# A change to a kernel

A Trainium2 kernel in Tile. Each change is traced through the code before it is run; then its result is given, and at the end why.

## The inputs

From the reference program:

~~~python
D_MODEL = 1024
BATCH = 1
SEQ = 512
DEPTH = 1
HG_WIDTH = D_MODEL // 2
HG_HEAD_DIM = 128
HG_HEADS = HG_WIDTH // HG_HEAD_DIM
ML_WIDTH = D_MODEL - HG_WIDTH
ML_V_DIM = 128
ML_HEADS = ML_WIDTH // ML_V_DIM
ML_QK_DIM = ML_V_DIM // 2
D_MIX = HG_WIDTH + ML_WIDTH
CONV_WIDTH = 4
D_FF = 2816
CHUNK = 64
EPS = 1e-6
SPLIT_SIZES = (HG_WIDTH, HG_WIDTH, HG_WIDTH, HG_WIDTH,
               ML_HEADS * ML_QK_DIM, ML_HEADS * ML_QK_DIM,
               ML_WIDTH, ML_WIDTH,
               ML_HEADS, ML_HEADS)
D_IN = 4 * HG_WIDTH + 2 * ML_HEADS * ML_QK_DIM + 2 * ML_WIDTH + 2 * ML_HEADS
kernel_name = "hymba_hgrn2_mlstm_macaron_sandwich"
_drawn_inputs = setup_inputs
def setup_inputs(seed: int = 0) -> dict:
    key = jax.random.key(seed)
    ks = jax.random.split(key, 16)
    nrm = jax.random.normal
    gate_bias = jnp.concatenate([
        0.1 * nrm(ks[8], (DEPTH, ML_HEADS)),
        jnp.linspace(3.0, 6.0, ML_HEADS)[None, :] + 0.1 * nrm(ks[9], (DEPTH, ML_HEADS))], axis=-1)
    return {
        "x": nrm(ks[0], (BATCH, SEQ, D_MODEL), jnp.float32),
        "norm_pre": 1.0 + 0.05 * nrm(ks[1], (DEPTH, 3, D_MODEL)),
        "norm_post": 1.0 + 0.05 * nrm(ks[2], (DEPTH, 3, D_MODEL)),
        "ffn1_w_in": nrm(ks[3], (DEPTH, D_MODEL, 2 * D_FF)) * D_MODEL ** -0.5,
        "ffn1_w_out": nrm(ks[4], (DEPTH, D_FF, D_MODEL)) * D_FF ** -0.5,
        "w_mix_in": nrm(ks[5], (DEPTH, D_MODEL, D_IN)) * D_MODEL ** -0.5,
        "conv_w": nrm(ks[6], (DEPTH, CONV_WIDTH, 2 * ML_HEADS * ML_QK_DIM)) * CONV_WIDTH ** -0.5,
        "conv_b": 0.02 * nrm(ks[7], (DEPTH, 2 * ML_HEADS * ML_QK_DIM)),
        "mlstm_gate_bias": gate_bias,
        "hgrn_lb_logits": 0.5 * nrm(ks[10], (DEPTH + 1, HG_WIDTH)),
        "hgrn_norm": 1.0 + 0.05 * nrm(ks[11], (DEPTH, HG_WIDTH)),
        "mlstm_norm": 1.0 + 0.05 * nrm(ks[12], (DEPTH, ML_WIDTH)),
        "w_mix_out": nrm(ks[13], (DEPTH, D_MIX, D_MODEL)) * D_MIX ** -0.5,
        "ffn2_w_in": nrm(ks[14], (DEPTH, D_MODEL, 2 * D_FF)) * D_MODEL ** -0.5,
        "ffn2_w_out": nrm(ks[15], (DEPTH, D_FF, D_MODEL)) * D_FF ** -0.5,
    }
def setup_inputs(seed=0):
    import zlib
    import numpy as np
    out = dict(_drawn_inputs(seed))
    spreads = {}
    factors = {'conv_b': 4.876}
    for name, (base, spread) in spreads.items():
        noise = np.random.default_rng([zlib.crc32(name.encode()), seed]).standard_normal(out[name].shape)
        drawn = base * np.exp(spread * noise) if base else spread * noise
        out[name] = __import__('jax').numpy.asarray(drawn.astype(out[name].dtype))
    for name, factor in factors.items():
        out[name] = (out[name] * factor).astype(out[name].dtype)
    return out
~~~

## The kernel

This version passes the check below. Parts that the changes do not touch are left out, as marked.

~~~python
from collections import deque
from contextlib import ExitStack, contextmanager
import concourse.bass as bass
import concourse.tile as tile
from concourse import mybir
from concourse.masks import make_identity
F32 = mybir.dt.float32
F32R = mybir.dt.float32r
AF = mybir.ActivationFunctionType
ALU = mybir.AluOpType
PSUM = bass.MemoryType.PSUM
P = 128
T = 512
D = 1024
FF = 2816
NT = T // P
# ... lines 17 to 19 left out
RAW, WBUF, PAD, LATE, NEXT, FRONT, STEP = 3, 4, 128, 112, 64, 96, 16
# ... lines 21 to 25 left out
NH = 4
W = 512
# ... lines 28 to 72 left out
LIES = {"any": (0, -16, -80, 48), "mix": (-16, 0, -80, 48), "out": (-80, 48, 0, -16)}
# ... lines 74 to 79 left out
        self.key, self.loads, self.rows, self.adds, self.dst, self.sums = key, loads, rows, adds, dst, sums
        self.reads = {key, *(k for pair in adds for k in pair)}
class Layer:
    def __init__(self, ctx, tc, aps):
# ... lines 84 to 86 left out
        pool = lambda name, **kw: ctx.enter_context(tc.tile_pool(name=name, bufs=1, **kw))
# ... lines 88 to 101 left out
        dram = ctx.enter_context(tc.tile_pool(name="sums", bufs=1, space=bass.MemoryType.DRAM))
        self.sums_of = {
            (f, h, k2): dram.tile([P, 4, QUARTER], F32, name=f"{f}sums{h}_{k2}")
            for f in ("f1", "f2") for h in range(2) for k2 in OUT[f][h] if k2 in QUARTERED[f][h]
        }
    def nm(self, s):
        self.uid += 1
        return f"{s}_{self.uid}"
    def ps(self):
        return self.psp.tile([P, 512], F32, tag="ps", bufs=8, name=self.nm("ps"))
    def col(self, n=1):
        return self.sp.tile([P, n], F32, tag=f"col{n}", bufs={1: 12}.get(n, 4), name=self.nm("col"))
    def gain(self, tag, row):
        g = self.cp.tile([P, D], F32, tag=tag, bufs=1, name=self.nm(tag))
        self.nc.sync.dma_start(g, row.broadcast_to([P, D]))
# ... lines 117 to 122 left out
        self.row = self.hf[:, 14:16, :].rearrange("p a t -> p (a t)")
# ... lines 124 to 126 left out
    def gain_row(self, row, h):
        v = slice(512 * h, 512 * h + 512)
        self.nc.sync.dma_start(self.row[0:1, v], row[:, v])
    def gain_pe(self):
        banks = []
        for h in range(2):
            banks.append(self.ps())
            self.nc.tensor.matmul(banks[h], self.ones, self.row[:, 512 * h : 512 * h + 512], start=True, stop=True)
        return banks
    def spin(self, n, x):
        for _ in range(n):
            self.nc.tensor.matmul(self.spare[:, :P], x, x, start=True, stop=True)
    def mm3(self, ps, sh, sl, mh, ml, start, stop, **kw):
        mm = self.nc.tensor.matmul
        mm(ps, sh, mh, start=start, stop=False, **kw)
        mm(ps, sh, ml, start=False, stop=False, **kw)
        mm(ps, sl, mh, start=False, stop=stop, **kw)
# ... lines 144 to 146 left out
    def weights(self, items):
# ... lines 148 to 159 left out
        for ld in order:
            ring = rings.setdefault(ld.ring, [])
            before = ring[-ld.depth] if len(ring) >= ld.depth else None
            at = -1 if before is None else users[before.key][-1]
            ats[ld] = max(at, users[ld.key][0] - ld.ahead, ats[ring[-1]] if ring else -1)
            ring.append(ld)
            if ld.group is not None:
                latest[ld.group] = max(latest.get(ld.group, -1), at)
# ... lines 168 to 190 left out
    def lie(self, kind):
        used = [o for _, o, _ in self.slot.values()]
        at = LIES[kind]
        first = 1 + (kind == "out")
        tries = [(n, d) for n in self.free for d in (at[:first] if n < 2 else at[first - 1 :: -1])]
        for n, d in tries + [(n, d) for d in at[first:] for n in self.free]:
# ... lines 197 to 199 left out
    def split(self):
# ... lines 201 to 203 left out
        _, a, b = raw.shape
# ... lines 205 to 220 left out
        if rows is None:
            nc.scalar.copy(hi, raw)
            yield
            self.low = nc.vector.tensor_tensor(lo, raw, hi.bitcast(F32), op=ALU.subtract)
        else:
            for j in range(a):
                nc.scalar.activation(hi[:, j], raw[:, j], AF.Copy, scale=rows[:, j : j + 1])
            yield
# ... lines 229 to 232 left out
        with self.behind(*self.hold):
            for out, other in it.adds:
                o, c = self.raw[out], self.raw[other]
                late = out[1] >= (HEAD if out[0] == "f1" else 1)
                added = (nc.vector if late else nc.gpsimd).tensor_tensor(o, o, c, op=ALU.add)
# ... lines 238 to 241 left out
        yield
# ... lines 243 to 251 left out
    def feed(self, most=WBUF):
        while self.items and self.alive + sum(not own for _, own in self.ready) < most:
            for _ in self.split():
# ... lines 255 to 265 left out
    def rpow(self, ss, a, b):
# ... lines 267 to 269 left out
        nc.gpsimd.tensor_scalar(m, ss, a, b, op0=ALU.mult, op1=ALU.add)
# ... lines 271 to 278 left out
    def two(self, dst, i, src):
        v = slice((i % 2) * P, (i % 2 + 1) * P)
# ... lines 281 to 285 left out
    def part(self, i, h, src):
        pv = self.turn(src, h)
        v = slice(i * P, (i + 1) * P)
        dst = self.xh[h][:, :, :, v]
        yield
        self.nc.scalar.copy(dst[:, 0], pv)
        yield
        self.nc.vector.tensor_tensor(dst[:, 1], pv, dst[:, 0].bitcast(F32), op=ALU.subtract)
        yield
        self.nc.scalar.copy(self.xf[h][:, :, v], pv)
        yield
    def sums(self, i, src):
        nc = self.nc
        v = slice((i % 2) * P, (i % 2 + 1) * P)
# ... lines 300 to 305 left out
        s1, s2, s3, s4 = self.left["e1"], self.sq[0], self.sq[2], self.sq[1]
        a21, two = self.left["e1"], self.left["e2"]
# ... lines 308 to 314 left out
        yield
# ... lines 316 to 319 left out
        yield
# ... lines 321 to 323 left out
        yield
# ... lines 325 to 327 left out
        yield
        hi(s4, p1)
        lo(s4, p1)
        yield
    def to_s(self, i, src):
        if i < 2:
            for h in range(2):
                g = self.part(i, h, src)
                for _ in range(3):
# ... lines 337 to 343 left out
    def rms(self, parts, scale=1.0, n=2):
# ... lines 345 to 347 left out
        for h in range(n):
            ss, m = self.col(), self.col()
            out = self.junk()[:, : parts[h].shape[1]]
            self.square = nc.scalar.activation(out, parts[h], AF.Square, accum_out=ss)
            nc.gpsimd.tensor_scalar(m, ss, s2 / D, b, op0=ALU.mult, op1=ALU.add)
            b = m
            yield
        r = self.col()
        self.pow = nc.gpsimd.tensor_tensor(r, b, self.nhalf[:, :1], op=ALU.pow)
        yield r
# ... lines 358 to 362 left out
    def root(self, i, turned=False):
        x = self.xs[:, i, :]
        parts = [x[:, :512], x[:, 512:]]
        *_, r = self.rms(parts[::-1] if turned else parts)
# ... lines 367 to 371 left out
    def scaled(self, i, g, r, xn, h):
        v = slice(512 * h, 512 * h + 512)
# ... lines 374 to 378 left out
        for ps, v in pieces:
# ... lines 380 to 383 left out
    def post1(self, i, y, parts, rms, pieces, g, out=None):
        nc = self.nc
        for ps, v in pieces:
# ... lines 387 to 393 left out
        for h, v in (late, (0, y)) if turned else ((0, y), late):
            x = self.xs[:, i, 512 * h : 512 * h + 512]
            with self.behind(*[added] * (turned and added is not None)):
                added = nc.vector.scalar_tensor_tensor(x, v, r, x, op0=ALU.mult, op1=ALU.add)
        self.added = [self.square, added]
    @contextmanager
    def behind(self, *instructions):
        with ExitStack() as stack:
            for i in instructions:
                stack.enter_context(self.tc.issue_after(i.ins))
            yield
    def last(self, mm, ys, pieces, g, after, trans, head, out=lambda i: ()):
# ... lines 406 to 418 left out
    def in_k(self, ps, w, k, hs):
        mm = self.nc.tensor.matmul
        for n, (a, b) in enumerate(((0, 0), (0, 1), (1, 0))):
            for m, (u0, u1) in enumerate(hs):
                mm(
                    ps[:, u0:u1], w[:, a, k, :], self.xop(k, b, u0, u1),
                    start=k + n + m == 0, stop=k == ND - 1 and n == 2, skip_group_check=True,
# ... lines 426 to 429 left out
        (w, ps), (a, b) = self.head[t], ((0, 0), (0, 1), (1, 0))[m]
# ... lines 431 to 453 left out
    def open_ffn(self, ctx, second=False):
        self.after_next, self.c22 = None, []
        self.second, self.filled = second, FILLED2 if second else FILLED
        hp = self.hpool = ctx.enter_context(self.tc.tile_pool(name=self.nm("hp"), bufs=1))
        self.hf = hp.tile([P, NF, T], F32, name=self.nm("hf"))
        self.xf = [self.hf[:, j : j + 2, :].rearrange("p a (b t) -> p (a b) t", t=HALF) for j in (NF - 4, NF - 2)]
        sq = [hp.tile([P, 2 * D + PAD], F32R, tag="s", bufs=3, name=self.nm("sq")) for _ in range(3)]
        self.sq = [self.both(self.place(t, LATE)) for t in sq]
        xq = [self.both(x) for x in self.xh]
        self.stay = [self.place(t, NEXT) for t in sq]
        self.left = {"p1": xq[0], "p2": xq[1], "p4": xq[3], "p5": xq[2], "p6": self.sq[0], "p7": self.sq[2], "p3": self.sq[1]}
# ... lines 465 to 467 left out
        self.hs, self.bank, self.later, self.u, self.had = deque(), {}, deque(), {}, set()
    def prod(self, p, t, feed=True):
# ... lines 470 to 475 left out
        ps = self.bank[into, t] = self.bank.get((into, t)) or self.ps()
        first = into == p and (t < self.filled or p not in ("p6", "p7"))
        wb = self.both(w)
        for n, (b, d) in enumerate(((0, 0), (0, 1), (1, 0))):
            for a in range(2):
                c, v = slice(HALF * a, HALF * (a + 1)), slice(P * a, P * (a + 1))
                for k in range(KH):
                    self.nc.tensor.matmul(
                        ps[:, c], wb[b][:, k, v], left[d][:, k, :],
                        start=first and a + n + k == 0, stop=n == 2 and k == KH - 1, skip_group_check=True,
# ... lines 486 to 488 left out
        self.had.add((p, t))
# ... lines 490 to 493 left out
    def after(self, p, t):
        had, bank, nc = self.had, self.bank, self.nc
# ... lines 496 to 522 left out
        elif p == "p6" and t < self.filled:
            u = self.u[t]
            tt(u, bank["p6", t], u, ALU.add)
# ... lines 526 to 532 left out
        elif p == "p7" and t < self.filled:
            tt(h1, self.two_by(bank["p7", t]), self.two_by(self.u[t]), ALU.add)
        elif p == "p7":
            nc.scalar.copy(h1, self.two_by(bank["p7", t]))
        elif p == "p3" and t < self.filled:
            c12 = bank["p6", t] = bank["p3", t]
            tt(c12, self.u[t], c12, ALU.add)
# ... lines 540 to 544 left out
    def holes(self):
        for _ in range(4):
            self.ps()
    def ffn_head(self, trans):
# ... lines 549 to 551 left out
        for _ in range(2):
# ... lines 553 to 576 left out
    def root_whole(self, i):
# ... lines 578 to 580 left out
        nc.scalar.activation(out, self.xs[:, i, :], AF.Square, accum_out=ss)
        nc.gpsimd.tensor_scalar(m, ss, 1.0 / D, EPS, op0=ALU.mult, op1=ALU.add)
        self.pow = nc.gpsimd.tensor_tensor(r, m, self.nhalf[:, :1], op=ALU.pow)
        return r
    def start(self, gpre):
# ... lines 586 to 588 left out
        v = [slice(512 * h, 512 * h + 512) for h in range(2)]
# ... lines 590 to 679 left out
    def full_split(self):
        for _ in self.split():
# ... lines 682 to 737 left out
    def h_sums(self, k2, stay):
# ... lines 739 to 745 left out
        tt(v[:, 1, 0], v[:, 0, 0], a[:, 1, 0], ALU.add)
        tt(v[:, :, 1], a[:, :, 1], v[:, 1:2, 0].broadcast_to([P, 2, 2, P]), ALU.subtract)
# ... lines 748 to 753 left out
    def sums_ahead(self, f, h, k2, early=False):
# ... lines 755 to 761 left out
        yield
        for a, b, v in ((0, 2, q[:, 0, :1].broadcast_to([P, 2, QUARTER])), (2, 3, to[:, :1]), (3, 4, to[:, 2:3])):
            with self.behind(*([self.selected] if f == "f2" else [])):
                nc.gpsimd.dma_start(to[:, a:b], v, accum_op=ALU.add)
            yield
# ... lines 767 to 772 left out
    def make_sums(self):
        n = min(3, len(self.begun))
        self.making += [self.begun.popleft() for _ in range(n)]
# ... lines 776 to 778 left out
    def ffn_out(self, gpost_row, scale, after, trans, head):
# ... lines 780 to 806 left out
        def plain(C, w, h, i, v, begin):
            hi, lo = ([t[:, kk * 512 : (kk + 1) * 512] if len(t.shape) == 2 else t[:, kk] for kk in range(2)] for t in h)
            c = i // 2
            out = C[i % 2][v][:, QUARTER * c : QUARTER * (c + 1)]
            for kk in range(2):
                for n, (a, b) in enumerate(((hi, 0), (hi, 1), (lo, 0))):
                    mm(
                        out, a[kk][:, i * P : (i + 1) * P], w[:, b, kk, QUARTER * v : QUARTER * (v + 1)],
                        start=begin and c == kk == n == 0, stop=kk == 1 and n == 2, skip_group_check=True,
                    )
        def product(ps, A, B, begin):
            for c in range(2):
                for n, (a, b) in enumerate(((0, 0), (0, 1), (1, 0))):
                    mm(
                        ps[:, QUARTER * c : QUARTER * (c + 1)], A[a][:, c], B[b],
                        start=begin and c == n == 0, stop=n == 2, skip_group_check=True,
                    )
        def quartered(C, M, a, s, begin, early):
# ... lines 825 to 828 left out
            product(C[1][1], A(3), quarter(w, 3), False)
            product(C[1][0], S(3), quarter(w, 2), False)
            self.drop(w)
            v, at = self.pull(), (1, 0, 2, 3)
            if early:
                product(C[0][1], A(2), quarter(v, at[3]), False)
            product(M["p7"], S(0), quarter(v, at[0]), begin)
            product(M["p5"], S(1), quarter(v, at[1]), begin)
            product(M["p6"], S(2), quarter(v, at[2]), begin)
            if not early:
                product(C[0][1], A(2), quarter(v, at[3]), False)
            self.drop(v)
        def common(M, t):
# ... lines 842 to 844 left out
            tt(q, M["p6"], q, ALU.add)
# ... lines 846 to 848 left out
        def add(C, T, u):
            for v in range(2):
                tt(C[u][v], C[u][v], T[u, v], ALU.add)
        def pieces(C, i):
            c = slice(QUARTER * (i // 2), QUARTER * (i // 2 + 1))
            return [(C[i % 2][v][:, c], slice(QUARTER * v, QUARTER * (v + 1))) for v in range(2)]
# ... lines 855 to 859 left out
        for half in range(2):
            C = [[self.ps() for _ in range(2)] for _ in range(2)]
            M, T, left = None, None, len(QF[half])
            for m, k2 in enumerate(OF[half][: PAIRS - LF * half]):
                more(n + 2)
                h, sums = made.popleft()
                if sums:
# ... lines 867 to 869 left out
                    quartered(C, M, h, sums, begin, half and OF[1][m : m + 2] == list(TWICE)[::-1])
                    left -= 1
                    if left == 0:
                        T = common(M, [self.hf[:, j, :] for j in ROWS] if half else [self.st("c") for _ in range(4)])
                else:
                    w = self.pull()
                    more(len(seq) if half and m == PAIRS - LF - 1 else n + 3)
                    for i in (0, 2, 1, 3):
                        for v in range(2):
                            plain(C, w, h, i, v, m == 0)
                        if i > 1 and T and m == PAIRS - 1:
                            add(C, T, i % 2)
# ... lines 882 to 889 left out
            if half == 0:
                ys = [self.post0(pieces(C, i), g, scale) for i in range(NT)]
# ... lines 892 to 897 left out
        hs = [made.popleft()[0] for _ in range(LF)]
        if not self.second:
            self.copies_early()
        add(C, T, 1)
        def chunk(i):
# ... lines 903 to 905 left out
            for v, n in vn:
                plain(C, ws[n], hs[n], i, v, False)
                if v and i == NT - 1:
                    self.drop(ws[n])
                if v and n == LF - 1 and i == 0:
                    add(C, T, 0)
                if n == LF - 1:
                    yield 2 - v
        self.last(chunk, ys, lambda i: pieces(C, i), g, after, trans, head, lambda i: (self.hf[:, 4 + i, :],))
        self.holes()
    def fill(self, n):
        for _ in range(n):
# ... lines 918 to 926 left out
    def job_f(self, name, then):
        w, ps = self.pull(), self.ps()
        if name in ("conv0", "conv1", "conv2", "conv3"):
            self.make_sums()
        for k in range(ND):
            self.in_k(ps, w, k, [(0, HALF), (HALF, T)])
            if k < ND - 1:
                yield
        self.drop(w)
        then(ps)
        self.got.add(name)
        yield
# ... lines 939 to 941 left out
    def job_t(self, name, then):
        acc = [self.ps() for _ in range(NT)]
        for k2 in range(ND // 2):
# ... lines 945 to 947 left out
            for i in range(NT):
                for kk in range(2):
                    self.t_mm(acc[i], w, 2 * k2 + kk, kk, i)
                    if kk == 0:
                        yield
                if i == NT - 1:
                    self.drop(w)
                if k2 == ND // 2 - 1:
                    then(i, acc[i])
                    if i == NT - 1:
                        self.got.add(name)
                yield
# ... lines 960 to 977 left out
    def ffn_items(self, name, w_in, w_out):
# ... lines 979 to 983 left out
        for t in range(1 - second, PAIRS):
# ... lines 985 to 992 left out
            for at, o, i in ((("p5", t), "a", "d"), (("p6", t), "a", "c"), (v1, "a", "b"), (v3, "b", "d")):
                adds.setdefault(at, []).append(((name, t, o), (name, t, i)))
# ... lines 995 to 1032 left out
    def lower_bound(self):
        nc, mc = self.nc, self.cp
# ... lines 1035 to 1042 left out
        nc.vector.tensor_tensor(e1, e0, e1, op=ALU.add)
        nc.vector.reciprocal(e1, e1)
        self.lb = mc.tile([P, 4], F32, name="lb")
        nc.vector.tensor_tensor(self.lb, e0, e1, op=ALU.mult)
        self.oml = mc.tile([P, 4], F32, name="oml")
        nc.vector.tensor_scalar(self.oml, self.lb, -1.0, 1.0, op0=ALU.mult, op1=ALU.add)
    def small_params(self):
        nc = self.nc
        mc = self.cp
# ... lines 1052 to 1059 left out
        self.gb = mc.tile([36, 1], F32, name="gb")
# ... lines 1061 to 1065 left out
        self.tiny = mc.tile([P, 1], F32, name="tiny")
        self.one = mc.tile([P, 1], F32, name="one")
# ... lines 1068 to 1070 left out
    def masks(self, mc, mb):
# ... lines 1072 to 1087 left out
        self.sel = mc.tile([36, 6, P], F32R, name="selr")
# ... lines 1089 to 1097 left out
    def forget_gates(self, mb):
# ... lines 1099 to 1111 left out
        for p, f in enumerate(fs):
            for a in range(2):
                h = 2 * p + a
                nc.vector.tensor_scalar(
                    f[:, a], f[:, a], self.oml[:, h : h + 1], self.lb[:, h : h + 1], op0=ALU.mult, op1=ALU.add
                )
            kk = mb.tile([P, 2, T], F32, tag="kk", bufs=2, name=self.nm("kk"))
            nc.vector.tensor_scalar(kk, f, -1.0, 1.0, op0=ALU.mult, op1=ALU.add)
# ... lines 1120 to 1122 left out
        for p, f in enumerate(fs):
            G = mb.tile([P, 2, T], F32, tag="G", bufs=2, name=self.nm("G"))
            for a in range(2):
                for c in range(NT):
                    s = slice(c * P, (c + 1) * P)
                    nc.vector.tensor_tensor_scan(G[:, a, s], self.one.broadcast_to([P, P]), f[:, a, s], 0.0, op0=ALU.mult, op1=ALU.add)
# ... lines 1129 to 1132 left out
    def hgrn_decays(self, p):
# ... lines 1134 to 1146 left out
        nc.vector.tensor_tensor(chunks(d), end.broadcast_to([P, 8, P]), chunks(H), op=ALU.subtract)
# ... lines 1148 to 1160 left out
    def hgrn_level(self, p, n, ke):
# ... lines 1162 to 1168 left out
        if c > 1:
            el = self.st("el")
            el3 = el.rearrange("p (b c) -> p b c", c=c)
            ref = blk(G)[:, :, 0, c - 1 : c].broadcast_to([P, 512 // c, c])
# ... lines 1173 to 1176 left out
        else:
            nc.vector.tensor_scalar(qe3, blk(kk)[:, :, 1, :], -1.0, 1.0, op0=ALU.mult, op1=ALU.add)
        yield
# ... lines 1180 to 1182 left out
        yield
        sc = self.ps()
        if c == 1:
            nc.tensor.matmul(sc, self.one.broadcast_to([P, P]), qe, start=True, stop=True)
# ... lines 1187 to 1191 left out
        yield
        r = self.rows(c)
        so = self.sT[:, 8 * p : 8 * p + 8, :].rearrange("p n (b two c) -> p n b two c", two=2, c=c)[:, :, :, 1, :]
        mk = self.mask[:, n : n + 1, :].broadcast_to([P, 8, 64]).rearrange("p n (b c) -> p n b c", c=c)
        nc.vector.copy_predicated(so[:r], mk[:r], sc.rearrange("p (n b c) -> p n b c", n=8, c=c)[:r])
        yield
    def hgrn_levels(self, p, kes, per, then=lambda: None):
# ... lines 1199 to 1227 left out
    def hgrn_diag(self, p):
        nc = self.nc
        for a in range(2):
            sc = self.ps()
            for c in range(NT):
                s = slice(c * P, (c + 1) * P)
                nc.tensor.matmul(sc[:, s], self.kk[p][:, a, s], self.q[p][:, a, s], start=True, stop=True)
            h = 2 * p + a
            nc.vector.copy_predicated(
                self.sT[:, 4 * h : 4 * h + 4, :], self.eye[:, None, :].broadcast_to([P, NT, P]), sc.rearrange("p (n s) -> p n s", s=P)
            )
    def hgrn_states(self):
        nc = self.nc
        banks = [self.ps() for _ in range(NT - 1)]
        for c, ps in enumerate(banks):
            for h in range(NH):
# ... lines 1244 to 1246 left out
        for c, ps in enumerate(banks):
            if c == 0:
                nc.vector.tensor_copy(self.S[:, :, 0, :], ps.rearrange("p (h v) -> p h v", h=NH))
            else:
                for h in range(NH):
                    nc.vector.scalar_tensor_tensor(
                        self.S[:, h, c, :], self.S[:, h, c - 1, :], self.eend[:, 4 * h + c : 4 * h + c + 1],
                        ps[:, h * P : (h + 1) * P], op0=ALU.mult, op1=ALU.add,
                    )
            self.fill(2)
    def gate_weights(self, mc, mb):
# ... lines 1258 to 1267 left out
    def job_rows(self):
        ps = self.ps()[:100]
        self.make_sums()
        for k in range(ND):
            for n in range(2):
                for m in range(2):
                    v = slice(HALF * m, HALF * (m + 1))
                    self.nc.tensor.matmul(
                        ps[:, v], self.gw[:, k, :], self.xop(k, n, HALF * m, HALF * (m + 1)),
                        start=k + n + m == 0, stop=k == ND - 1 and n == 1, skip_group_check=True,
                    )
            if k % 2 == 1 and k < ND - 1:
                yield
        self.z = self.mb.tile([36, 2, T], F32, tag="tmp", bufs=1, name="z")
        self.nc.scalar.copy(self.z[:, 1], ps[64:100])
        self.nc.vector.scalar_tensor_tensor(self.z[:, 0], ps[0:36], self.gb, self.z[:, 1], op0=ALU.add, op1=ALU.add)
        self.got.add("rows")
        yield
    def gate_rows(self, mc):
# ... lines 1287 to 1294 left out
        self.fill(3)
        nc.vector.scalar_tensor_tensor(lf, x, 0.0, lf, op0=ALU.min, op1=ALU.subtract)
        nc.vector.tensor_tensor_scan(B, self.one[32:36].broadcast_to([4, T]), lf, 0.0, op0=ALU.mult, op1=ALU.add)
        nc.vector.tensor_copy(b, B)
        nc.vector.tensor_tensor(i, i, b, op=ALU.subtract)
        nc.vector.tensor_tensor_scan(M, i, i, 0.0, op0=ALU.max, op1=ALU.max)
        self.fill(3)
        nm = mc.tile([36, T], F32R, name="nm2")
        nc.gpsimd.memset(nm.bitcast(I32), 0)
        nc.vector.tensor_scalar(nm[0:4], M, -1.0, None, op0=ALU.mult)
        nc.vector.scalar_tensor_tensor(nm[32:36], M, -1.0, nm[0:4].bitcast(F32), op0=ALU.mult, op1=ALU.subtract)
        self.nm2 = nm
        nc.vector.tensor_tensor(b, b, M, op=ALU.add)
        nc.scalar.activation(b, b, AF.Exp, scale=-1.0)
        self.fill(1)
        def by_tokens():
            pt = self.ps()
            for c in range(NT):
                s = slice(c * P, (c + 1) * P)
                nc.tensor.transpose(pt[:, 4 * c : 4 * c + 4], i[:, s], self.ident[:4, :4])
                nc.tensor.transpose(pt[:, 16 + 4 * c : 20 + 4 * c], b[:, s], self.ident[:4, :4])
            self.aT = mc.tile([P, NT, NH], F32, name="aT")
            self.emT = mc.tile([P, NT, NH], F32, name="emT")
            nc.vector.tensor_copy(self.aT, pt[:, 0:16].rearrange("p (c h) -> p c h", c=NT))
            nc.vector.tensor_copy(self.emT, pt[:, 16:32].rearrange("p (c h) -> p c h", c=NT))
        return by_tokens
    def neg_m(self, n):
        ps = self.ps()
        mm = self.nc.tensor.matmul
        mm(ps, self.sel[:, n, :], self.nm2, start=True, stop=True)
        return ps
    def conv(self, n, ps):
        nc = self.nc
        x = self.st("cx")
        nc.scalar.copy(x, ps)
        tap = lambda j: self.prm[:, 4 * j + n : 4 * j + n + 1]
        y = self.qk[:, n, :]
        nc.vector.tensor_scalar(y, x, tap(3), self.prm[:, 16 + n : 17 + n], op0=ALU.mult, op1=ALU.add)
        for j in range(3):
            s = 3 - j
            nc.vector.scalar_tensor_tensor(y[:, s:], x[:, : T - s], tap(j), y[:, s:], op0=ALU.mult, op1=ALU.add)
    def mlstm_head(self, h):
        nc = self.nc
        nm = self.neg_m(h)
        nm4 = nm.rearrange("p (c t) -> p c t", c=NT)
        e = self.st("e")
        e4 = e.rearrange("p (c t) -> p c t", c=NT)
        nc.vector.tensor_tensor(e4, nm4, self.aT[:, :, h : h + 1].broadcast_to([P, NT, P]), op=ALU.add)
        nc.vector.tensor_copy(self.nend[:, h, :].rearrange("p (c o) -> p c o", o=1), nm4[:, :, P - 1 : P])
        nc.vector.tensor_scalar(e, e, 0.0, None, op0=ALU.min)
        nc.scalar.activation(e, e, AF.Exp)
        nc.gpsimd.affine_select(
            e4, e4, pattern=[[0, NT], [1, P]], compare_op=ALU.is_ge, fill=0.0, base=0, channel_multiplier=-1
        )
        yield
        o = 64 * (h % 2)
        sc = self.ps()
        for c in range(NT):
            s = slice(c * P, (c + 1) * P)
            nc.tensor.matmul(sc[:, s], self.qk[o : o + 64, 2 + h // 2, s], self.qk[o : o + 64, h // 2, s], start=True, stop=True)
            yield
        nc.vector.scalar_tensor_tensor(self.pT[:, h, :], sc, 0.125, e, op0=ALU.mult, op1=ALU.mult)
        yield
    def mlstm_scores(self, mc):
        nc = self.nc
        self.nend = mc.tile([P, NH, NT], F32, name="nend")
        self.pT = mc.tile([P, NH, T], F32, name="pT")
        H = [self.mlstm_head(h) for h in range(NH)]
        next(H[0])
        next(H[1])
        for h in range(0, NH, 2):
            self.fill(3)
            for g in H[h + 2 : h + 4]:
                next(g)
            self.fill(3)
            for _ in range(NT + 1):
                next(H[h])
                next(H[h + 1])
        w = mc.tile([P, NT, NH], F32, name="w")
        nc.vector.tensor_tensor(w, self.aT, self.nend.rearrange("p h c -> p c h"), op=ALU.add)
# ... lines 1375 to 1382 stand in the diff
            ns = self.st("ns")
            nc.scalar.copy(ns, nm)
            n4 = ns.rearrange("p (c t) -> p c t", c=NT)
            d = self.st("dq", 3 * P)
            nc.vector.tensor_tensor(
                d.rearrange("p (c t) -> p c t", c=3), n4[:, 1:, :], n4[:, :3, P - 1 : P].broadcast_to([P, 3, P]), op=ALU.subtract
            )
            nc.scalar.activation(d, d, AF.Exp)
            dc = self.col(2)
            nc.vector.tensor_tensor(
                dc.rearrange("p (c o) -> p c o", o=1), n4[:, 1:3, P - 1 : P], n4[:, 0:2, P - 1 : P], op=ALU.subtract
            )
            nc.scalar.activation(dc, dc, AF.Exp)
            dcs.append(dc)
            wp = self.col(8)[:, :6]
            nc.vector.tensor_copy(wp.rearrange("p (c a) -> p c a", a=2), w[:, :3, 2 * p : 2 * p + 2])
            pt = self.ps()
            for c in range(3):
                nc.tensor.transpose(pt[:, c * P : (c + 1) * P], self.qk[:, 2 + p, c * P : (c + 1) * P], self.ident)
            nc.vector.tensor_tensor(
                self.kw[:, p].rearrange("p c (a d) -> p (c a) d", a=2),
                pt[:, : 3 * P].rearrange("p (n d) -> p n d", d=64),
                wp[:, :, None].broadcast_to([P, 6, 64]),
                op=ALU.mult,
            )
            nc.vector.scalar_tensor_tensor(self.qdm[:, p, :], self.qk[:, p, P:], 0.125, d, op0=ALU.mult, op1=ALU.mult)
            self.fill(3)
        banks = {}
        for c in range(3):
            for p in range(2):
# ... lines 1413 to 1433 stand in the diff
        ph = self.ps()
        for h in range(NH):
            o = ph[:, h * P : (h + 1) * P]
            nc.tensor.matmul(o, self.sT[:, 4 * h + c, :], self.vh[:, c, h, :], start=True, stop=c == 0)
            if c:
                nc.tensor.matmul(o, self.qd[:, h, (c - 1) * P : c * P], self.S[:, h, c - 1, :], start=False, stop=True)
        sq = self.sp.tile([P, 512], F32, tag="junk", bufs=1, name=self.nm("sq"))
        nc.scalar.activation(sq, ph, AF.Square)
        yield
        ss = self.col(4)
        nc.vector.tensor_reduce(ss, sq.rearrange("p (h v) -> p h v", h=4), axis=mybir.AxisListType.X, op=ALU.add)
        f = self.rpow(ss, 1.0 / P, EPS)
        yield
        y = self.y[:, c, :W]
        for h in range(NH):
            v = slice(h * P, (h + 1) * P)
            nc.vector.scalar_tensor_tensor(y[:, v], ph[:, v], f[:, h : h + 1], y[:, v], op0=ALU.mult, op1=ALU.mult)
        yield
# ... lines 1452 to 1473 stand in the diff
        nc.vector.reciprocal(r, ab)
        nc.vector.tensor_tensor(ss, ss, r, op=ALU.mult)
        nc.vector.tensor_tensor(ss, ss, r, op=ALU.mult)
# ... lines 1477 to 1488 stand in the diff
        G = [make(c) for c in range(NT)]
        for s in range(NT + 2):
            for back in (2, 1, 0):
                if 0 <= s - back < NT:
                    next(G[s - back])
            self.fill(n)
    def mixer(self):
        nc, tc = self.nc, self.tc
        self.got, self.jobs = set(), deque()
        self.sums_due("f2", AHEAD, EARLY)
        with tc.tile_pool(name="ma", bufs=1) as ma:
            self.vh = ma.tile([P, NT, NH, P], F32, name="vh")
            self.vm = ma.tile([P, NT, NH, 129], F32, name="vm")
            self.qk = ma.tile([P, NT, T], F32, name="qk")
            self.sT = ma.tile([P, 16, P], F32, name="sT")
            self.qd = ma.tile([P, NH, 3 * P], F32, name="qd")
            self.kdt = ma.tile([P, NH, 3 * P], F32, name="kdt")
            self.S = self.kdt.rearrange("p h (c v) -> p h c v", v=P)
            self.eend = ma.tile([P, 16], F32, name="eend")
            with tc.tile_pool(name="mb", bufs=1) as mb:
                self.mb = mb
                kes = [mb.tile([P, 2, T], F32, name=f"ke{n}") for n in range(2)]
                self.q = [mb.tile([P, 2, T], F32, tag="q", bufs=2, name=f"q{p}") for p in range(2)]
                qps = {}
                for n in range(NH):
                    self.jobs.append(self.job_f(f"hq{n}", lambda ps, n=n: qps.__setitem__(n, ps)))
                for n in range(4):
                    self.jobs.append(self.job_f(f"conv{n}", lambda ps, n=n: self.conv(n, ps)))
                self.jobs.append(self.job_rows())
                self.jobs.append(self.job_t("hi", lambda i, ps: nc.scalar.copy(self.vh[:, i].rearrange("p h v -> p (h v)"), ps)))
                self.jobs.append(
                    self.job_t("mv", lambda i, ps: nc.scalar.copy(self.vm[:, i, :, :P], ps.rearrange("p (h v) -> p h v", h=NH)))
                )
                with tc.issue_after(self.pow.ins):
                    self.gate_weights(ma, mb)
                self.forget_gates(mb)
                for ke in kes:
                    nc.scalar.copy(ke, self.kk[0])
                with tc.issue_after(self.pow.ins):
                    nc.gpsimd.memset(self.sT, 0.0)
                    self.masks(ma, mb)
                    nc.gpsimd.memset(self.vm[:, :, :, P : P + 1], 1.0)
                self.until("hq3")
                for n in range(NH):
                    nc.scalar.activation(self.q[n // 2][:, n % 2], qps[n], AF.Silu)
                self.hgrn_levels(0, kes, FILL[0])
                self.until("rows")
                nc.scalar.activation(self.qk, self.qk, AF.Silu)
                self.hgrn_levels(1, kes, FILL[1], self.gate_rows(ma))
            with tc.tile_pool(name="mc", bufs=1) as mc:
                self.y = mc.tile([P, NT, D], F32, name="y")
                self.jobs.append(self.job_t("hg", lambda i, ps: nc.scalar.activation(self.y[:, i, :W], ps, AF.Silu)))
                self.until("hi")
                self.hgrn_states()
                self.mlstm_scores(mc)
                self.jobs.append(self.job_t("mo", self.gate_mo))
                self.chunks(self.mlstm_values, FILL[2])
                self.until("hg")
                self.chunks(self.hgrn_values, FILL[3])
                self.until("mo")
                for i in range(NT):
                    self.to_t(i, self.y[:, i], (0,))
                self.mix_out0()
    def gate_mo(self, i, ps):
        nc = self.nc
        g = self.st("mo")
        nc.scalar.activation(g, ps, AF.Sigmoid)
        y = self.y[:, i, W:]
        nc.vector.tensor_tensor(y, y, g, op=ALU.mult)
    def mix_out0(self):
        self.g = self.gain("gpost", self.norm_post[0][1:2, :])
        acc = [self.ps() for _ in range(NT)]
        self.ys = []
        for part in range(2):
            ws = [self.pull() for _ in range(2)]
            for i in range(NT):
                if part:
                    self.to_t(i, self.y[:, i], (1,))
                for n, w in enumerate(ws):
                    for kk in range(2):
                        self.t_mm(acc[i], w, 2 * (2 * part + n) + kk, kk, i)
                if part:
                    self.ys.append(self.post0([(acc[i], slice(0, 512))], self.g, 1.0))
            for w in ws:
                self.drop(w)
    def mix_out1(self, *then):
        acc = [self.ps() for _ in range(NT)]
        ws = [self.pull() for _ in range(4)]
        def mm4(i):
            for k2, w in enumerate(ws):
# ... lines 1579 to 1582 left out
                yield 3 - k2
        self.last(mm4, self.ys, lambda i: [(acc[i], slice(0, 512))], self.g, *then)
def layer(tc, aps):
    with ExitStack() as ctx:
# ... lines 1587 to 1595 left out
        def norm(i, row=None):
# ... lines 1597 to 1611 left out
        def store(i):
            for h in range(2):
                v = slice(512 * h, 512 * h + 512)
                nc.sync.dma_start(out[0, i * P : (i + 1) * P, v], L.xs[:, i, v])
        with ExitStack() as f1:
            L.open_ffn(f1)
            with tc.manual_schedule():
                first = L.start_loads()
                L.warm()
                for i in range(NT):
                    for h in range(2):
                        v = slice(512 * h, 512 * h + 512)
# ... lines 1624 to 1667 left out
~~~

## The check

Each version is built for the chip and then run in the instruction-level simulator with its race detector on. The run must end, and the outputs must be finite and agree with the reference within bounds. A version can fail by a data race, a semaphore race, a deadlock, NaN or inf, wrong values, a read of memory that it has not written, or a refusal by the build. The simulator fills memory that was never written with NaN and refuses most reads of bytes that still belong to an earlier tile. Tile gives a tile its slot at its first write; tiles of one tag take their slots in the order in which the code first writes them, while other ready work may be reordered; a deadlock over slots is found when the kernel is built. The race detector takes semaphore waits and drains, with what follows from them, as order. Queue order serves between TensorE's matmuls and transposes, except in the row-tile case below; on another engine it does not order a compute instruction's write after an earlier compute instruction's read, whatever the distance. It also counts as data races, when nothing orders them, two engines on one PSUM bank and 32-partition quadrant, reads included; two matmuls from different row tiles of one tiling mode into one bank and quadrant; and two Pool instructions in which different Q7 cores both read or both write the same 16 partitions, the cores being counted from each operand's start partition. A wait on an engine's compute instruction covers its earlier compute instructions. Most reads of SBUF or PSUM bytes last written under another tensor's name are refused, padding included.

## Change 1, to the kernel above

~~~diff
--- before.py
+++ after.py
@@ -1375,8 +1375,7 @@
         nc.scalar.activation(w, w, AF.Exp)
         self.qdm = mc.tile([P, 2, 3 * P], F32, name="qdm")
         self.kw = mc.tile([P, 2, 3, P], F32, name="kw")
-        self.C = mc.tile([P, 2, 3, 258], F32, name="C")
-        nc.gpsimd.memset(self.C, 0.0)
+        self.C = mc.tile([P, 2, 3, 129], F32, name="C")
         dcs = []
         for p in range(2):
             nm = self.neg_m(4 + p)
@@ -1413,21 +1412,19 @@
                 if c < 2:
                     for at in ((0, p), (1, p)) if c == 0 else ((2, p),):
                         ps = banks[at] = self.ps()
-                        nc.tensor.matmul(
-                            ps[:, :258], self.kw[:, p, at[0], :],
-                            self.vm[:, at[0], 2 * p : 2 * p + 2, :].rearrange("p a v -> p (a v)"), start=True, stop=True,
-                        )
+                        for a in range(2):
+                            r = slice(64 * a, 64 * a + 64)
+                            nc.tensor.matmul(
+                                ps[r, :129], self.kw[:, p, at[0], r], self.vm[:, at[0], 2 * p + a, :], start=True, stop=True
+                            )
             for p in range(2):
                 ps = banks[c, p]
-                for a in range(2):
-                    r = slice(64 * a, 64 * a + 64)
-                    v = slice(129 * a, 129 * a + 129)
-                    if c == 0:
-                        nc.vector.tensor_copy(self.C[r, p, 0, v], ps[r, v])
-                    else:
-                        nc.vector.scalar_tensor_tensor(
-                            self.C[r, p, c, v], self.C[r, p, c - 1, v], dcs[p][r, c - 1 : c], ps[r, v], op0=ALU.mult, op1=ALU.add
-                        )
+                if c == 0:
+                    nc.vector.tensor_copy(self.C[:, p, 0], ps[:, :129])
+                else:
+                    nc.vector.scalar_tensor_tensor(
+                        self.C[:, p, c], self.C[:, p, c - 1], dcs[p][:, c - 1 : c], ps[:, :129], op0=ALU.mult, op1=ALU.add
+                    )
             self.fill(2)
     def hgrn_values(self, c):
         nc = self.nc
@@ -1452,22 +1449,27 @@
     def mlstm_values(self, c):
         nc = self.nc
         s = slice(c * P, (c + 1) * P)
-        pm = []
-        for p in range(2):
-            ps = self.ps()
-            if c:
-                nc.tensor.matmul(ps[:, :258], self.qdm[:, p, (c - 1) * P : c * P], self.C[:, p, c - 1, :], start=True, stop=False)
-            for a in range(2):
-                o = ps[:, 129 * a : 129 * a + 129]
-                nc.tensor.matmul(o, self.pT[:, 2 * p + a, s], self.vm[:, c, 2 * p + a, :], start=c == 0, stop=c == 0 or a == 1)
-            pm.append(ps[:, :258].rearrange("p (a v) -> p a v", a=2))
+        banks = [self.ps() for _ in range(2)]
+        if c:
+            for h in range(NH):
+                r, o = slice(64 * (h % 2), 64 * (h % 2) + 64), banks[h % 2][:, 129 * (h // 2) : 129 * (h // 2) + 129]
+                nc.tensor.matmul(
+                    o, self.qdm[r, h // 2, (c - 1) * P : c * P], self.C[r, h // 2, c - 1, :], start=h < 2, stop=False, skip_group_check=True
+                )
+        for h in range(NH):
+            o = banks[h % 2][:, 129 * (h // 2) : 129 * (h // 2) + 129]
+            nc.tensor.matmul(
+                o, self.pT[:, h, s], self.vm[:, c, h, :], start=c == 0 and h < 2, stop=True, skip_group_check=True
+            )
+        pm = [ps[:, :258].rearrange("p (q v) -> p q v", q=2) for ps in banks]
         sq = self.sp.tile([P, 512], F32, tag="junk", bufs=1, name=self.nm("sq"))
         den, ab, ss, r = self.col(4), self.col(4), self.col(4), self.col(4)
-        for p in range(2):
-            nc.scalar.activation(sq[:, 256 * p : 256 * p + 256].rearrange("p (a v) -> p a v", a=2), pm[p][:, :, :P], AF.Square)
-        yield
-        for p in range(2):
-            nc.vector.tensor_copy(den[:, 2 * p : 2 * p + 2].rearrange("p (a o) -> p a o", o=1), pm[p][:, :, P : P + 1])
+        heads = lambda t, a: t.rearrange("p (q a v) -> p q a v", q=2, a=2)[:, :, a, :]
+        for a in range(2):
+            nc.scalar.activation(heads(sq, a), pm[a][:, :, :P], AF.Square)
+        yield
+        for a in range(2):
+            nc.vector.tensor_copy(heads(den, a), pm[a][:, :, P : P + 1])
         nc.vector.tensor_reduce(ss, sq.rearrange("p (h v) -> p h v", h=4), axis=mybir.AxisListType.X, op=ALU.add)
         nc.vector.scalar_tensor_tensor(ab, den, -1.0, den, op0=ALU.mult, op1=ALU.max)
         nc.vector.tensor_tensor(ab, ab, self.emT[:, c, :], op=ALU.max)
@@ -1477,12 +1479,9 @@
         f = self.rpow(ss, 1.0 / P, EPS)
         nc.gpsimd.tensor_tensor(f, f, r, op=ALU.mult)
         yield
-        for p in range(2):
+        for a in range(2):
             nc.vector.tensor_tensor(
-                self.y[:, c, W + 256 * p : W + 256 * p + 256].rearrange("p (a v) -> p a v", a=2),
-                pm[p][:, :, :P],
-                f[:, 2 * p : 2 * p + 2].rearrange("p (a o) -> p a o", o=1).broadcast_to([P, 2, P]),
-                op=ALU.mult,
+                heads(self.y[:, c, W:], a), pm[a][:, :, :P], heads(f, a).broadcast_to([P, 2, P]), op=ALU.mult
             )
         yield
     def chunks(self, make, n):
~~~

### Trace

**Step 1. The diff in order.**
- `mlstm_scores`, allocation: `self.C` goes from `[P, 2, 3, 258]` to `[P, 2, 3, 129]` in SBUF pool `mc`, and the Pool memset goes.
- `mlstm_scores`, state matmuls: one [128 x 258] product per bank becomes two, of 64 output partitions and 129 columns each.
- State update: two half-partition Vector instructions become one over 128 partitions.
- `mlstm_values`, matmuls: two PSUM tiles of tag `ps` are now indexed by head parity instead of pair. The inter-chunk product becomes four matmuls with 64 contraction rows.
- Square, denominator copy and final multiply: indexed by parity through `heads`, with strided views of `sq`, `den`, `f` and `self.y`.

**Step 2. Is every byte of C written before it is read?** The memset had covered the off-diagonal zeros. The new writers are `tensor_copy(self.C[:, p, 0], ps[:, :129])` for c = 0, and the `scalar_tensor_tensor` into `self.C[:, p, c]` for c = 1, 2. Over p = 0, 1 that covers all 2 x 3 x 129 elements on 128 partitions. `mlstm_values` reads `self.C[r, h // 2, c - 1, :]` for c = 1..3, thus slots 0, 1, 2. All are written under that name. The tile shrinks from 6192 to 3096 bytes per partition, so space is no concern.

**Step 3. State matmuls.** For c = 0, p = 0 the keys are (0,0) and (1,0); p = 1 gives (0,1) and (1,1); c = 1 adds (2,0) and (2,1); c = 2 adds none. Six banks, as before. For key (0,0):
- a = 0: out `ps[0:64, :129]`, stationary `kw[:, 0, 0, 0:64]`, moving `vm[:, 0, 0, :]`, [128,129].
- a = 1: out `ps[64:128, :129]`, stationary `kw[:, 0, 0, 64:128]`, moving `vm[:, 0, 1, :]`.

The layout `"p c (a d) -> p (c a) d"` with d = 64 puts head a's keys in columns 64a..64a+63, so the slice is the right head. Output starts 0 and 64 are legal column tiles.

Does the second `start=True` wipe the first half? The Trainium skill's PSUM page says that the clear reaches the whole 2 KiB bank but only in the 32-partition quadrants written. a = 0 clears quadrants 0 and 1, a = 1 clears 2 and 3. No accumulation follows either. Both use all 128 rows, so they are different column tiles on disjoint quadrants, not different row tiles. No conflict arises.

**Step 4. State update.** `ps[:, :129]` covers 128 partitions, all written by the two matmuls; Tile orders the Vector read behind both. The scalar `dcs[p][:, c - 1 : c]` is [P,1] per partition. The old code read it as `dcs[p][r, ...]` for both halves, so the full column carries the same values. One input is PSUM, the others are SBUF starting at partition 0. The output slot c is disjoint from slot c - 1; the read-after-write across c is a tracked tile dependency. Legal and same arithmetic.

**Step 5. Row tiles in `mlstm_values`, c = 1.** Column slice (c-1)*128 = 0:128.
- h = 0: r = 0:64, bank 0, columns 0:129, start.
- h = 1: r = 64:128, bank 1, columns 0:129, start.
- h = 2: r = 0:64, bank 0, columns 129:258, no start.
- h = 3: r = 64:128, bank 1, columns 129:258, no start.

Can two different row tiles of one mode meet in one bank and quadrant? Row tile 0 writes only `banks[0]` and row tile 64 only `banks[1]`, because both slice and bank use h % 2. The two tiles are live together, so they do not share a bank. Then the `pT` products use all 128 rows, a different tiling mode; queue order serves there. c = 2 and c = 3 repeat this with columns 128:256 and 256:384, inside 3 * P.

Across chunks a slot may change from parity 1 to parity 0. The new first write must await release of the old tile, which awaits its Scalar and Vector readers, and those awaited the old matmuls. That is semaphore order.

**Step 6. Written bits in each bank.** For c >= 1, h = 0 clears bank 0 in all four quadrants (128 outputs) and sets columns 0:129. h = 2 finds columns 129:258 clear and overwrites, setting them. The `pT` products for h = 0 and h = 2 have `start=c == 0 and h < 2`, False, so both add. Bank 1 behaves alike with h = 1, 3. For c = 0, `pT` h = 0 and 1 start, while h = 2 and 3 find clear bits and overwrite. Every column gets exactly its sum.

Could h = 2 be issued ahead of h = 0, so that the later start clears its bits? Both write one bank of one tile; Tile tracks that by bank and gives two TensorE instructions queue order, which follows code order. Since the writes come from one row tile, that order is enough. The open groups are covered by `skip_group_check=True`.

**Step 7. Values and operands.** Head h = 2p + a takes `qdm[64a:64a+64, p]` and `C[64a:64a+64, p]`, matching partition starts. The old product had zeros off the diagonal, so dropping them changes no sum. Both are F32; each output has 129 columns, and columns 0:258 fit the 512-column bank.

**Step 8. Views after the matmuls.** `pm[a]` is [P, 2, 129] with q the pair. `heads(sq, a)` splits 512 into q = 2, a = 2, v = 128 and gives [P, 2, 128] at head 2q + a, so a = 1, q = 1 lands at 384:512, head 3. `heads(den, a)` has v = 1, shape [P, 2, 1], columns a and a + 2, matching `pm[a][:, :, P : P + 1]`. Both loop passes fill all of `sq` and `den` before the reduce and `ab`. `heads(f, a).broadcast_to([P, 2, P])` matches `heads(self.y[:, c, W:], a)`, where `W:` is 512 columns. The order of `emT[:, c, :]` is by head, consistent.

The name `r` is a slice in the loop, but `den, ab, ss, r = ...` rebinds it before `reciprocal(r, ab)`. Nothing reads the slice afterwards.

**Step 9. Slots and engine neighbours.** First writes are bank 0 then bank 1, the order of the `self.ps()` calls. `chunks` runs back = 2 before back = 0, so at most two chunks hold four banks beside `job_t`'s four, eight in all, unchanged. Scalar reads and Vector reads of one bank are on different engines, but Tile serializes pairs in one bank. The removed memset leaves no hand-written wait behind; the later Pool work has dependencies of its own.

**Step 10. Weighing.** No fault was found. The riskiest new access is the pair of 64-row products; `banks[h % 2]` closes it by keeping each row tile in its own bank. Next is the shared bank with one start, closed by `start=h < 2` and same-bank queue order. The version is expected to pass.

Verdict before the run: it passes the check (chance of passing: 88 in 100).

### Result

The version passed the check. It also gave the right result on a Trainium2 chip.

## Why change 1 passed

A near version failed with a data race:

~~~text
PsumBankConflict: PSUM bank conflict (core 0): PE WRITE(ps_483_5924) and the earlier PE WRITE(ps_483_5924) both use PSUM bank 1, partitions 0-31, and nothing orders them: the earlier instruction is PE instruction #3995 and engine PE is only synchronized with PE instructions through #3970. PSUM collision: two Tensor Engine matmuls from different row tiles (stationary operands at SBUF partitions 0 and 64, tiling mode 64x128) write the same PSUM bank quadrant (partitions 0-127 and 0-127) without ordering. The PE array runs different row tiles of one tiling mode concurrently; on trn2 this is NRT error 1004 (PSUM_COLLISION) at 4 or more fp32 columns per matmul and silently wrong sums at 1-2 colum [cut]
~~~

From that version to this one (the hunks that bear on the fault; one other is left out):

~~~diff
--- before.py
+++ after.py
@@ -1450,22 +1450,25 @@
         nc = self.nc
         s = slice(c * P, (c + 1) * P)
-        pm = []
-        for p in range(2):
-            ps = self.ps()
-            if c:
-                for a in range(2):
-                    r, o = slice(64 * a, 64 * a + 64), ps[:, 129 * a : 129 * a + 129]
-                    nc.tensor.matmul(o, self.qdm[r, p, (c - 1) * P : c * P], self.C[r, p, c - 1, :], start=True, stop=False)
-            for a in range(2):
-                o = ps[:, 129 * a : 129 * a + 129]
-                nc.tensor.matmul(o, self.pT[:, 2 * p + a, s], self.vm[:, c, 2 * p + a, :], start=c == 0, stop=True)
-            pm.append(ps[:, :258].rearrange("p (a v) -> p a v", a=2))
+        banks = [self.ps() for _ in range(2)]
+        if c:
+            for h in range(NH):
+                r, o = slice(64 * (h % 2), 64 * (h % 2) + 64), banks[h % 2][:, 129 * (h // 2) : 129 * (h // 2) + 129]
+                nc.tensor.matmul(
+                    o, self.qdm[r, h // 2, (c - 1) * P : c * P], self.C[r, h // 2, c - 1, :], start=h < 2, stop=False, skip_group_check=True
+                )
+        for h in range(NH):
+            o = banks[h % 2][:, 129 * (h // 2) : 129 * (h // 2) + 129]
+            nc.tensor.matmul(
+                o, self.pT[:, h, s], self.vm[:, c, h, :], start=c == 0 and h < 2, stop=True, skip_group_check=True
+            )
+        pm = [ps[:, :258].rearrange("p (q v) -> p q v", q=2) for ps in banks]
         sq = self.sp.tile([P, 512], F32, tag="junk", bufs=1, name=self.nm("sq"))
         den, ab, ss, r = self.col(4), self.col(4), self.col(4), self.col(4)
-        for p in range(2):
-            nc.scalar.activation(sq[:, 256 * p : 256 * p + 256].rearrange("p (a v) -> p a v", a=2), pm[p][:, :, :P], AF.Square)
-        yield
-        for p in range(2):
-            nc.vector.tensor_copy(den[:, 2 * p : 2 * p + 2].rearrange("p (a o) -> p a o", o=1), pm[p][:, :, P : P + 1])
+        heads = lambda t, a: t.rearrange("p (q a v) -> p q a v", q=2, a=2)[:, :, a, :]
+        for a in range(2):
+            nc.scalar.activation(heads(sq, a), pm[a][:, :, :P], AF.Square)
+        yield
+        for a in range(2):
+            nc.vector.tensor_copy(heads(den, a), pm[a][:, :, P : P + 1])
         nc.vector.tensor_reduce(ss, sq.rearrange("p (h v) -> p h v", h=4), axis=mybir.AxisListType.X, op=ALU.add)
         nc.vector.scalar_tensor_tensor(ab, den, -1.0, den, op0=ALU.mult, op1=ALU.max)
~~~

The change could most easily have broken at the 64-row products in `mlstm_values`. Heads of parity 0 read SBUF partitions 0 to 63 and heads of parity 1 read 64 to 127, so they are two row tiles of one mode.

The near version gave both heads of a pair one bank: `o = ps[:, 129 * a : 129 * a + 129]` with `r = slice(64 * a, 64 * a + 64)`. Its message names those features: stationary operands at partitions 0 and 64, mode 64x128, both writing partitions 0-127 of bank 1, unordered. Disjoint columns do not help.

Here `banks[h % 2]` follows the same parity as the row slice, so each row tile keeps its own bank. The rule is in the message and in the Trainium skill's PSUM page, which says software must keep different row tiles off one bank at the same time.

With both heads' products from `C` issued before their `pT` products, as here for c >= 1, sharing a bank between two heads of one parity also needs a single clear (or, on trn2, a Vector memset of the region to 0 and no `start`). `start=h < 2` gives it: heads 2 and 3 find clear bits and overwrite, and every `pT` product for c >= 1 then adds. On the chip the second `start=True` of the near version would have cleared the first head's bits, and its `pT` product would have replaced the term from `C` (not run: the race stopped the simulation first).

The trace in hindsight. Step 5 decided it, by matching `h % 2` in the slice and in the bank; step 6 closed the written bits. Recounted: `C` is 6192 bytes before and 3096 after; six state banks; 258 of 512 columns used; query slices 0:128, 128:256 and 256:384. Step 9's "eight in all" rests partly on the left-out lines of `fill` and on `spare`, whose allocation is not printed; the pass settles that the slots do not deadlock. The chip run, not the simulator pass, shows the right result on hardware.

To carry over. When a matmul is split into contraction halves at SBUF partitions 0 and 64, check that the two row tiles never write one PSUM bank and quadrant unordered, disjoint columns included, and that heads whose accumulation groups are open at once in one bank and quadrant have one `start` before their accumulation (or, on trn2, a Vector memset of the region to 0 and no `start`).
